# A change to a kernel

A Trainium2 kernel in raw Bass. Each change is traced through the code before it is run; then its result is given, and at the end why.

## The inputs

From the reference program:

~~~python
D_MODEL = 1024
BATCH = 1
SEQ = 512
DEPTH = 2
DEC_BATCH = 8
DEC_SEQ = 1
PAST_LEN = 1024
PAGE_SIZE = 128
N_A_LAYERS = DEPTH // 2
N_B_LAYERS = DEPTH - N_A_LAYERS
A_HEADS = 8
A_DK = D_MODEL // A_HEADS
A_DV = D_MODEL // A_HEADS
CONV_W = 4
CHUNK = 64
A_QKV = 2 * A_HEADS * A_DK + A_HEADS * A_DV
A_IN = A_QKV + A_HEADS * A_DV + 2 * A_HEADS
B_HEADS = 16
B_KV_HEADS = 4
B_HD = D_MODEL // B_HEADS
B_GROUP = B_HEADS // B_KV_HEADS
WINDOW = 128
BLOCK = 128
ROT_DIM = B_HD // 4
ROPE_THETA = 500000.0
D_FF = 2816
N_EXPERTS = 8
TOP_K = 2
D_FF_EXPERT = 1024
N_DENSE = (DEPTH + 1) // 2
N_MOE = DEPTH // 2
EPS = 1e-6
kernel_name = "yoco_gdn_swa_sink_moe_step"
~~~

The reference program's inputs, by name, type and shape:

~~~text
x_prompt: float32 [1, 512, 1024]
x_sample: float32 [8, 1, 1024]
state_conv: float32 [1, 8, 3, 3072]
state_delta: float32 [1, 8, 8, 128, 128]
cache_k_win: float32 [8, 128, 4, 64]
cache_v_win: float32 [8, 128, 4, 64]
a_norm: float32 [1, 1024]
a_w_in: float32 [1, 1024, 4112]
a_conv_w: float32 [1, 4, 3072]
a_A_log: float32 [1, 8]
a_dt_bias: float32 [1, 8]
a_o_norm: float32 [1, 128]
a_w_out: float32 [1, 1024, 1024]
kv_norm: float32 [1024]
w_kv: float32 [1024, 512]
k_norm: float32 [64]
b_norm: float32 [1, 1024]
b_w_q: float32 [1, 1024, 1024]
b_q_norm: float32 [1, 64]
b_sinks: float32 [1, 16]
b_w_o: float32 [1, 1024, 1024]
ffn_norm: float32 [2, 1024]
dense_w_gu: float32 [1, 1024, 5632]
dense_w_down: float32 [1, 2816, 1024]
moe_router: float32 [1, 1024, 8]
moe_router_b: float32 [1, 8]
moe_w_gu: float32 [1, 8, 1024, 2048]
moe_w_down: float32 [1, 8, 1024, 1024]
~~~

## The kernel

This version passes the check below. Parts that the changes do not touch are left out, as marked.

~~~python
from contextlib import ExitStack
import numpy as np
import concourse.bass as bass
from concourse import mybir
F32 = mybir.dt.float32
F32R = mybir.dt.float32r
I32 = mybir.dt.int32
ALU = mybir.AluOpType
ACT = mybir.ActivationFunctionType
AX = mybir.AxisListType.X
ds = bass.ds
D = 1024
KT = D // 128
TP, TS = 512, 8
NT = TP + TS
HALF = NT // 2
AH, DK = 8, 128
NQKV = 3 * AH
# ... lines 19 to 22 left out
NE, FE = 8, 1024
SLOTS = 160
# ... lines 25 to 27 left out
ROUNDS = -(-NT // SLOTS)
BH, BKV, HD = 16, 4, 64
WIN = 128
PAST = 1024
EPS = 1e-6
NEG = -1e30
CHUNK = 2048
CI, CONE, CU, CHALFEYE = (128 * i for i in range(4))
# ... lines 36 to 43 left out
CEXP = CNEW + 8
# ... lines 45 to 55 left out
VA, VKV, VB, VF, VO, VK, VQ = 0, 8, 16, 24, 40, 41, 42
NVEC = 43
# ... lines 58 to 64 left out
    at = i % 64
# ... lines 66 to 112 left out
    def __init__(self, eng, sem, base=0):
        self.eng, self.sem, self.base, self.k = eng, sem, base, 0
    def link(self, ins):
        self.k += 1
        ins.then_inc(self.sem, 1)
        self.eng.wait_ge(self.sem, self.base + self.k)
# ... lines 119 to 122 left out
def split_buffers(nc, ctx, name):
    return [ctx.enter_context(nc.sbuf_tensor(f"{name}_{part}", [128, KT, NT], F32R)) for part in ("hi", "lo")]
def placed(nc, name, shape, dt, at):
    return nc.alloc_sbuf_tensor_at(name, shape, dt, offset=at)
def shared_buffers(nc, ctx):
    c = Core()
    c.base = {}
    def sb(name, shape, dt=F32):
        c.base[name] = -(-nc.sbuf_base // 32) * 32
        return ctx.enter_context(nc.sbuf_tensor(name, shape, dt))
    c.sem = lambda name: nc.alloc_semaphore(name=name)
    c.cst = sb("cst", [128, NEARLY])
    c.vec = sb("vec", [128, NVEC])
    c.h = sb("h", [128, KT, NT])
    c.w_raw = sb("w_raw", [128, 2, CHUNK])
    c.w_hi = sb("w_hi", [128, 2, CHUNK], F32R)
    c.w_lo = sb("w_lo", [128, 2, CHUNK], F32R)
    c.scratch = sb("scratch", [128, 2, NT])
    c.pair = sb("pair", [128, 2, NT])
    c.P = ctx.enter_context(nc.psum_tensor("P", [128, 8, 512], F32))
    c.raw_loaded = [c.sem("raw_loaded0"), c.sem("raw_loaded1")]
    c.hi_done = c.sem("hi_done")
    c.lo_done = c.sem("lo_done")
    return c
def cols(c, at, n=128):
    return c.cst[:, at:at + n] if at < NEARLY else c.late[:, at - NEARLY:at - NEARLY + n]
def slot(c, s):
    return c.P[:, 2 * s:2 * s + 2, 0:HALF]
def halves(ap):
    return ap.rearrange("p (b t) -> p b t", b=2)
def load_chunk(c, sp, number, s, src, wait=True):
# ... lines 154 to 159 left out
    else:
        dst = c.w_raw[:, s, 0:k_tiles * width].rearrange("p (k f) -> p k f", k=k_tiles)
        half = k_tiles // 2
# ... lines 163 to 168 left out
def three_products(nc, out, w_hi, w_lo, x_hi, x_lo, first, last):
    for n, (w, x) in enumerate(((w_hi, x_hi), (w_hi, x_lo), (w_lo, x_hi))):
        for b in range(2):
            ins = nc.tensor.matmul(out[:, b], w, x[:, b * HALF:(b + 1) * HALF],
                                   start=(first and n == 0), stop=(last and n == 2))
    return ins
class Stream:
    def __init__(self, base, n, src):
        assert base % 2 == 0 and n % 2 == 0
        self.base, self.n, self.src = base, n, src
        self.end = base + n
    def number(self, i, j):
        return i * 2 + (self.base + j)
    def start(self, c, sp, wait=True):
# ... lines 183 to 186 left out
    def rest(self, c, sp):
        with sp.Fori(1, self.n // 2) as i:
            for j in range(2):
                load_chunk(c, sp, self.number(i, j), j, self.src(i, j))
    def split_hi(self, nc, c, act, i, j):
        act.wait_ge(c.raw_loaded[j % 2], i * 32 + 32 * ((self.base + j) // 2 + 1))
        nc.scalar.activation(c.w_hi[:, j % 2], c.w_raw[:, j % 2], ACT.Copy).then_inc(c.hi_done, 1)
    def split_lo(self, nc, c, dve, i, j):
        dve.wait_ge(c.hi_done, self.number(i, j) + 1)
        nc.vector.tensor_tensor(c.w_lo[:, j % 2], c.w_raw[:, j % 2], c.w_hi[:, j % 2].bitcast(F32),
                                ALU.subtract).then_inc(c.lo_done, 1)
# ... lines 198 to 207 left out
class Handover:
    def __init__(self, c, name, gain, x, rstd, late):
        self.gain, self.late = gain, late
        self.x_hi, self.x_lo = x
        self.rstd, self.total = rstd, c.scratch[:, 0]
        self.hi_ready, self.lo_ready, self.squared, self.added, self.summed, self.mean_ready, self.root_ready, self.rstd_ready = (
            c.sem(f"{name}_{s}") for s in ("x_hi", "x_lo", "squared", "squares_added", "summed", "mean", "root", "rstd"))
    def factor(self, c, k):
        return c.vec[:, self.gain + k:self.gain + k + 1]
    def high(self, nc, c, act, k):
        nc.scalar.activation(self.x_hi[:, k], c.h[:, k], ACT.Copy, scale=self.factor(c, k)).then_inc(self.hi_ready, 1)
    def low(self, nc, c, dve, k):
        dve.wait_ge(self.hi_ready, k + 1)
        nc.vector.scalar_tensor_tensor(self.x_lo[:, k], c.h[:, k], self.factor(c, k), self.x_hi[:, k].bitcast(F32),
                                       ALU.mult, ALU.subtract).then_inc(self.lo_ready, 1)
    def square(self, nc, c, act, k):
        if k >= 2:
            act.wait_ge(self.added, k - 1)
        nc.scalar.activation(c.pair[:, k % 2], c.h[:, k], ACT.Square).then_inc(self.squared, 1)
    def gather(self, nc, c, pool, k):
        pool.wait_ge(self.squared, k + 1)
        if k == 0:
            nc.gpsimd.tensor_copy(self.total, c.pair[:, 0]).then_inc(self.added, 1)
        else:
            pool.wait_ge(self.added, k)
            nc.gpsimd.tensor_tensor(self.total, self.total, c.pair[:, k % 2], ALU.add).then_inc(self.added, 1)
    def wait_tile(self, c, pe, k):
        pe.wait_ge(self.lo_ready, k + 1)
    def sum_up(self, c, pe, s):
        pe.wait_ge(self.added, KT)
        for b in range(2):
            ins = pe.matmul(slot(c, s)[:, b], cols(c, CONE), self.total[:, b * HALF:(b + 1) * HALF], start=True, stop=True)
        ins.then_inc(self.summed, 1)
    def root(self, nc, act):
        act.wait_ge(self.mean_ready, 1)
        nc.scalar.activation(self.rstd, self.rstd, ACT.Sqrt).then_inc(self.root_ready, 1)
    def finish(self, nc, c, dve, s):
        dve.wait_ge(self.summed, 1)
        nc.vector.tensor_scalar(halves(self.rstd), slot(c, s), 1.0 / D, EPS, ALU.mult, ALU.add).then_inc(self.mean_ready, 1)
# ... lines 247 to 312 stand in the diff
            parts = [(VA, 8, as_rows(io["a_norm"][0])), (VKV, 8, as_rows(io["kv_norm"])),
                     (VB, 8, as_rows(io["b_norm"][0])), (VF, 8, as_rows(io["ffn_norm"][0])),
                     (VF + 8, 8, as_rows(io["ffn_norm"][1])), (VO, 1, io["a_o_norm"])]
# ... lines 316 to 419 stand in the diff
                nc.scalar.activation(L.edge[:, t], u[:, TP:TP + 11], ACT.Copy)
                nc.scalar.activation(L.y[:, t % 3], u[:, 3:3 + NT], ACT.Copy,
                                     scale=L.conv_w[:, 3 * NQKV + t:3 * NQKV + t + 1]).then_inc(y_started, 1)
# ... lines 423 to 430 stand in the diff
                if t % 2:
                    split((t + 3) // 2)
# ... lines 433 to 438 stand in the diff
            act.wait_ge(own_a, 1)
# ... lines 440 to 455 stand in the diff
            def take(t):
                dve.wait_ge(ready, t + 1)
                if t >= 3:
                    dve.wait_ge(convolved, min(t - 2, NQKV))
                if t >= NQKV + 3:
                    dve.wait_ge(z_done, t - NQKV - 2)
# ... lines 462 to 468 stand in the diff
                    ins = nc.vector.scalar_tensor_tensor(y[:, 0:TP], u[:, tap:tap + TP],
                                                         L.conv_w[:, tap * NQKV + t:tap * NQKV + t + 1], y[:, 0:TP], ALU.mult, ALU.add)
# ... lines 471 to 485 stand in the diff
                take(t)
                if t:
                    convolve(t - 1)
                if t % 2:
                    split((t + 3) // 2)
                if t == 1:
# ... lines 492 to 497 stand in the diff
            for t in range(NQKV + 1, 2 * st.n):
                take(t)
                if t % 2:
                    split((t + 3) // 2)
                if t == NQKV + 3:
                    dve.wait_ge(act_step, 3)
                    step.link(nc.vector.scalar_tensor_tensor(t3, t1, 0.0, t2, ALU.max, ALU.add))
                    step.link(nc.vector.tensor_scalar(gb[0:AH, :], t3, L.a_rate[:], -1.0, ALU.mult, ALU.mult))
                    for part, row in ((0, 0), (1, 32)):
                        step.link(nc.vector.tensor_tensor(
                            L.gate_spread[:, part * 64:part * 64 + 64].rearrange("p (h b) -> p h b", b=TS),
                            gb[:, TP:NT].unsqueeze(1).broadcast_to([128, AH, TS]),
                            cols(c, CI + row, AH).unsqueeze(2).broadcast_to([128, AH, TS]), ALU.mult))
def narrow_product(nc, pe, out, w_hi, w_lo, c):
    for k in range(KT):
        ins = three_products(nc, out, w_hi[:, k], w_lo[:, k], c.x_hi[:, k], c.x_lo[:, k], k == 0, k == KT - 1)
    return ins
def head_norm_phase(nc, c, name, tiles, width, rows_buf, mean=True, split=False, picks=None):
    sem = lambda s: c.sem(f"{name}_{s}")
    squared, summed, root, inverse, spread, scaled = (sem(s) for s in
        ("squared", "summed", "root", "inverse", "spread", "scaled"))
    gated, hi_ready = (sem("gated"), sem("hi_ready")) if split else (None, None)
    n, per = len(tiles), 128 // width
    R = n * per
    rows, inv = rows_buf[0:R, 0], rows_buf[0:R, 1]
    def to_rows(t):
        at = (CTALL if per == 1 else CTWIN) + MAXR - per * t
        return cols(c, at, R)
    with nc.Block() as block:
        @block.scalar
        def _(act):
            for t in range(n):
                if t >= 2:
                    act.wait_ge(summed, t - 1)
                nc.scalar.activation(c.pair[:, t % 2], tiles[t][0], ACT.Square).then_inc(squared, 1)
            act.wait_ge(summed, n)
            nc.scalar.activation(halves(rows), slot(c, 0)[0:R], ACT.Sqrt, scale=1.0 / width if mean else 1.0,
                                 bias=c.cst[0:R, CEPS:CEPS + 1]).then_inc(root, 1)
            if split:
                for t in range(n):
                    act.wait_ge(gated, t + 1)
                    nc.scalar.activation(c.x_hi[:, t], tiles[t][0], ACT.Copy).then_inc(hi_ready, 1)
        @block.tensor
        def _(pe):
            for t in range(n):
                pe.wait_ge(squared, t + 1)
# ... lines 544 to 547 left out
            pe.wait_ge(inverse, 1)
# ... lines 549 to 578 left out
HL = AH // 2
# ... lines 580 to 583 left out
        self.at = {who: 0 for who in steps}
# ... lines 585 to 593 left out
def delta_phase(nc, c, io, L, sp_next):
    by_level = lambda *names: [f"{name}{s}" for s in LEVELS for name in names]
    prep, inv, chain = ([Lane(c, f"{what}{g}", steps) for g in range(2)] for what, steps in (
        ("prep", {"pe": ["decay", "k_tok", "kk", "qk", "v_tok", "ssq"],
                  "act": ["e_last", "e_left", "e_tok", "e_row", "k_copy", "e_attn", "sq_k", "root"],
                  "dve": ["left", "diff", "LT", "c", "attn", "VP", "q_dec", "bq"],
                  "pool": ["sq_q", "mask", "LT"]}),
        ("inv", {"pe": ["E1"] + by_level("Y", "XW") + ["Y64", "W64"],
# ... lines 602 to 608 left out
    sem = lambda s: c.sem(f"delta_{s}")
    own, cleared, levelled, stored = (sem(s) for s in ("own", "cleared", "levelled", "stored"))
    edge_turned, edge_read, edge_stored = (sem(f"edge_{s}") for s in ("turned", "read", "stored"))
# ... lines 612 to 615 left out
    L.s_stored, L.stored = s_stored, stored
    gates_pe, gates_dve = sem("gates_pe"), sem("gates_dve")
    ident, ones = cols(c, CI), cols(c, CONE)
    both = (0, 1)
    bank = lambda g, b: c.P[:, 4 * g + b].rearrange("p (h x) -> p h x", h=HL)
    half = lambda g, b, i: c.P[:, 4 * g + b, 256 * i:256 * i + 256].rearrange("p (h x) -> p h x", h=HL)
# ... lines 622 to 635 left out
    S = L.s_state
    Z = L.over_raw
# ... lines 638 to 642 left out
    k_row, v_row, q_mem, junk = (Z[:, 256 * i:256 * i + 256].rearrange("p (k d) -> p k d", k=2) for i in range(4))
# ... lines 644 to 647 left out
    col = lambda i: L.s_col[:, 2 * i:2 * i + 2]
# ... lines 649 to 651 left out
    with nc.Block() as block:
# ... lines 653 to 672 left out
        def _(pool):
            low = pool.to_reg(NEG)
# ... lines 675 to 714 left out
                    chain[g].done(nc.gpsimd.tensor_tensor(big("S", g, n + 1), big("S", g, n), per_head(small("e_last", g, n)), ALU.mult),
                                  "pool", n, "S_dec")
# ... lines 717 to 770 left out
        def _(pe):
            def turn(to, of):
                for h in range(HL):
                    ins = pe.transpose(to[:, h], of[:, h], ident)
                return ins
# ... lines 776 to 1018 left out
        def _(act):
            def copy(to, of, **more):
                return nc.scalar.activation(to, of, ACT.Copy, **more)
# ... lines 1022 to 1355 left out
class Split:
    def __init__(self, c, src):
        self.src, self.hi_ready, self.low_ready = src, c.sem("split_hi_ready"), c.sem("split_low_ready")
    def high(self, nc, c, act, tiles):
        for k in tiles:
            nc.scalar.activation(c.x_hi[:, k], self.src[:, k], ACT.Copy).then_inc(self.hi_ready, 1)
    def wait_tile(self, c, pe, k):
        pe.wait_ge(self.low_ready, k + 1)
    def low(self, nc, c, dve, tiles):
        for k in tiles:
            dve.wait_ge(self.hi_ready, k + 1)
            nc.vector.tensor_tensor(c.x_lo[:, k], self.src[:, k], c.x_hi[:, k].bitcast(F32), ALU.subtract).then_inc(self.low_ready, 1)
def add_to_residual_phase(nc, c, name, st, sp_first, sp_next, split, onward, nxt):
    ready, evacuated, hi_half, lo_half = (c.sem(f"{name}_{s}") for s in ("ready", "evacuated", "first_hi_half", "first_lo_half"))
# ... lines 1370 to 1372 left out
        def _(sp):
            sp_first(sp)
            st.rest(c, sp)
            sp_next(sp)
# ... lines 1377 to 1435 left out
        def _(pool):
            for k in range(KT):
                if k not in onward.late:
                    onward.gather(nc, c, pool, k)
def gate_up_tensor(nc, c, pe, number, at, ready, gate_read, up_read, j, norm=None):
# ... lines 1441 to 1454 left out
    ready, gate_read, up_read, silu_done, f_made, f_hi_ready, f_ready, down_ready, added, late = sems
    rstd = halves(inward.rstd)
# ... lines 1457 to 1459 left out
        def _(sp):
            st_gu.rest(c, sp)
            st_down.start(c, sp)
            st_down.rest(c, sp)
            sp.wait_ge(f_ready, NFF)
            sp.dma_start(c.late[:], io["constants"][:, NEARLY:NCST]).then_inc(late, 16)
            sp_next(sp)
            sp.wait_ge(late, 16)
        @block.gpsimd
        def _(pool):
            for k in inward.late:
                inward.gather(nc, c, pool, k)
            for k in range(KT):
                if k not in onward.late:
                    onward.gather(nc, c, pool, k)
# ... lines 1475 to 1576 left out
        self.hi_done, self.lo_done, self.used = c.sem("moe_hi_done"), c.sem("moe_lo_done"), c.sem("moe_used")
# ... lines 1578 to 1584 left out
        self.at = {what: m for m, what in enumerate(order)}
# ... lines 1586 to 1589 left out
        half = slice(0, FE) if kind == "gate" else slice(FE, 2 * FE)
# ... lines 1591 to 1595 left out
    def split_hi(self, nc, act, r, m):
        s = m % len(self.raw)
        act.wait_ge(self.loaded[s], r * (16 * self.n // len(self.raw)) + 16 * (m // len(self.raw) + 1))
        act.wait_ge(self.used, r * self.n + (m + 3))
        nc.scalar.activation(self.hi[m % 6], self.raw[s], ACT.Copy).then_inc(self.hi_done, 1)
    def split_lo(self, nc, dve, r, m):
        dve.wait_ge(self.hi_done, r * self.n + (m + 1))
        dve.wait_ge(self.used, r * self.n + (m + 3))
        nc.vector.tensor_tensor(self.lo[m % 6], self.raw[m % len(self.raw)], self.hi[m % 6].bitcast(F32),
                                ALU.subtract).then_inc(self.lo_done, 1)
# ... lines 1606 to 1610 left out
def out_and_expert_phase(nc, c, io, L, st, xs, ys):
    sem = lambda s: c.sem(f"moe_{s}")
# ... lines 1613 to 1625 left out
    NB = NCH + 1
# ... lines 1627 to 1634 left out
    x_hi = c.x_hi[:].rearrange("p k t -> p (k t)")
# ... lines 1636 to 1638 left out
    x_lo = c.x_lo[:].rearrange("p k t -> p (k t)").bitcast(F32)
# ... lines 1640 to 1649 left out
    ident = cols(c, CI)
    n_tiles = KT
    lg, one, two, cand, tmp, chosen, past, comb, slots, kept, rel = (L.r_work[:, i] for i in range(11))
    m1, m2, g1, g2, rstd, lo_slot, hi_slot, g_lo, g_hi = (L.r_stat[:, i] for i in range(9))
# ... lines 1654 to 1658 left out
    with nc.Block() as block:
        @block.sync
        def _(sp):
            st.rest(c, sp)
            bound = sp.alloc_register("sp_rounds")
            with sp.Fori(0, bound) as r:
                sp.sem_inc(round_open, 1)
                def store_y(e):
# ... lines 1667 to 1672 left out
                    base = r * (NE * SLOTS) + e * SLOTS
# ... lines 1674 to 1733 left out
        def _(pe):
# ... lines 1735 to 1772 left out
            with pe.Fori(0, bound) as r:
                def index(e, bank, at):
                    pe.wait_ge(picked, r * NE + (e + 1))
                    for first, many, col in ((0, BASE, at), (BASE, OVER, at + 1)):
                        for n, rows in blocks:
                            ins = pe.matmul(c.P[0:many, bank, col:col + 1], L.pick[0:rows, e % 2, n, first:first + many],
                                            cols(c, CTOK + n, 1)[0:rows], start=(n == 0), stop=(n == NCH))
                    ins.then_inc(indexed, 1)
# ... lines 1781 to 1796 left out
                def products(kind, e, p, bank, over, at, hi, lo, extra):
                    pair = (2 * p, 2 * p + 1)
                    def base(used):
                        for t in pair:
                            m = w.at[kind, e, t]
                            w_hi, w_lo = w.hi[m % 6], w.lo[m % 6]
# ... lines 1803 to 1948 left out
        def _(dve):
# ... lines 1950 to 1984 left out
            number = cols(c, CEXP, NE).unsqueeze(1).broadcast_to([128, NB, NE])
# ... lines 1986 to 2130 left out
def project_phase(nc, c, inward, other, st_kv, st_q, sp_next, kv, q):
    ready, evacuated = c.sem("kvq_ready"), c.sem("kvq_evacuated")
# ... lines 2133 to 2137 left out
        def _(sp):
            st_q.start(c, sp)
            st_q.rest(c, sp)
            sp_next(sp)
        @block.gpsimd
        def _(pool):
            for k in inward.late:
                inward.gather(nc, c, pool, k)
# ... lines 2146 to 2164 left out
        def _(act):
            for k in inward.late:
                inward.high(nc, c, act, k)
                inward.square(nc, c, act, k)
            for l in range(n - 1):
                if l:
                    act.wait_ge(ready, 2 * l)
                st, at = streams[l + 1]
                st.split_hi(nc, c, act, 0, at)
                if l == 0:
                    for k in range(KT):
                        other.high(nc, c, act, k)
                    inward.root(nc, act)
        @block.vector
        def _(dve):
            dve.sem_inc(evacuated, 4)
            for k in inward.late:
                inward.low(nc, c, dve, k)
            for l in range(n):
                if l + 1 < n:
                    st, at = streams[l + 1]
                    st.split_lo(nc, c, dve, 0, at)
                if l == 0:
                    for k in range(KT):
                        other.low(nc, c, dve, k)
                    inward.finish(nc, c, dve, 2)
                for t in (2 * l, 2 * l + 1):
                    dve.wait_ge(ready, t + 1)
                    nc.vector.tensor_tensor(halves(out(t)), slot(c, t % 4), halves(inward.rstd), ALU.mult).then_inc(evacuated, 1)
def rotary_phase(nc, c, L):
    sem = lambda s: c.sem(f"rotary_{s}")
    turned, own, done = sem("turned"), sem("own"), sem("done")
# ... lines 2197 to 2200 left out
        def _(pe):
            def product(s, w, x):
                for b in range(2):
                    ins = pe.matmul(slot(c, s)[:, b], w, x[:, b * HALF:(b + 1) * HALF], start=True, stop=True)
                return ins
            for t in range(n_q):
                if t >= 2:
                    pe.wait_ge(done, t - 1)
                product(t % 2, cols(c, CROT), L.q[:, t]).then_inc(turned, 1)
            for kv in range(BKV):
                pe.wait_ge(done, n_q + kv)
                x = L.kv[:, kv // 2]
                product(0, cols(c, CRD0 if kv % 2 == 0 else CRD1), x).then_inc(turned, 1)
                product(1, cols(c, CD0 if kv % 2 == 0 else CD1), x).then_inc(turned, 1)
# ... lines 2215 to 2229 left out
def window_phase(nc, c, io, L):
    sem = lambda s: c.sem(f"window_{s}")
    turned, read, stored = sem("turned"), sem("read"), sem("stored")
    row = lambda ap: ap.rearrange("t h d -> t (h d)")
    with nc.Block() as block:
# ... lines 2235 to 2250 left out
        def _(pe):
            ident = cols(c, CI)
# ... lines 2253 to 2282 left out
def attend_phase(nc, c, L):
    sem = lambda s: c.sem(f"attend_{s}")
    scored, shifted, weighed, divided, turned, placed, summed, out_hi, out_lo, own = (sem(s) for s in
        ("scored", "shifted", "weighed", "divided", "turned", "placed", "summed", "out_hi", "out_lo", "own"))
    N = NCH * BKV
    at = lambda i: (i // BKV, i % BKV)
# ... lines 2289 to 2299 left out
    square = lambda ap: ap.rearrange("p (u t) -> p u t", u=2)
    out = lambda i: c.P[:, 6 + i % 2, 0:256].rearrange("p (t q) -> p t q", t=2)
    with nc.Block() as block:
        @block.tensor
        def _(pe):
# ... lines 2305 to 2313 left out
            def turn(i):
                pe.wait_ge(divided, i + 1)
                if i >= 1:
                    pe.wait_ge(placed, i)
                for g in range(GQ):
                    for k in range(keys(i) // 128):
                        ins = pe.transpose(turned_probs[:, 2 * g + k], probs(i)[:, g, k * 128:(k + 1) * 128], cols(c, CI))
                ins.then_inc(turned, 1)
# ... lines 2322 to 2343 left out
        def _(dve):
# ... lines 2345 to 2357 left out
            def low(i):
                blk, kv = at(i)
                dve.wait_ge(out_hi, i + 1)
                x = (slice(None), slice(2 * kv, 2 * kv + 2), slice(blk * 128, blk * 128 + 128))
                nc.vector.tensor_tensor(c.x_lo[x], out(i), c.x_hi[x].bitcast(F32), ALU.subtract).then_inc(out_lo, 1)
# ... lines 2363 to 2405 left out
def sample_attend_phase(nc, c, L):
    sem = lambda s: c.sem(f"one_{s}")
    pe_step, act_step, own = sem("pe_step"), sem("act_step"), sem("own")
    ident = cols(c, CI)
    qz, kT, sT, sT2, p, st = L.qz, L.k_turned, L.scores_t, L.scores_t2, L.one_probs, L.one_stat
# ... lines 2411 to 2504 left out
def decoder_step(nc, io):
    k_p_n = lambda w: w.rearrange("(k p) n -> p k n", p=128)
    wide = lambda w: (lambda i, j: k_p_n(w)[:, :, ds(i * 512 + j * 256, 256)])
    s_in = Stream(0, (NQKV * 128 + D) // 256, wide(io["a_w_in"][0]))
# ... lines 2509 to 2517 left out
    ys = nc.dram_tensor("expert_out", [ROUNDS * NE * SLOTS, D], F32).ap()
    with ExitStack() as whole:
        c = shared_buffers(nc, whole)
        before = nc.snapshot_sems()
        L = Layer()
        def alloc(ctx, tag="", **shapes):
            return [ctx.enter_context(nc.sbuf_tensor(name + tag, shape, F32R if name.endswith(("_hi", "_lo")) else F32))
                    for name, shape in shapes.items()]
        nothing = lambda sp: None
        with ExitStack() as layer_a:
            start = -(-nc.sbuf_base // 32) * 32
            (L.a_log, L.dt_bias, L.a_rate, L.edge, L.g_tok, L.b_tok, L.G_tok, L.gb_sample, L.levels) = alloc(
                 layer_a, a_log=[AH, 1], dt_bias=[AH, 1], a_rate=[AH, 1], edge=[128, NQKV, 11],
                 g_tok=[128, NCH, AH], b_tok=[128, NCH, AH], G_tok=[128, NCH, AH], gb_sample=[128, 2 * AH * TS],
                 levels=[128, 6, 64])
            def based(name, shape):
                c.base[name] = -(-nc.sbuf_base // 32) * 32
                return layer_a.enter_context(nc.sbuf_tensor(name, shape, F32))
# ... lines 2536 to 2543 left out
            ab_at = gate_at - 3 * KT * 64 * 4
            L.ab_raw, L.ab_hi, L.ab_lo = (placed(nc, name, [128, KT, 64], dt, ab_at + i * KT * 64 * 4)
                                          for i, (name, dt) in enumerate((("ab_raw", F32), ("ab_hi", F32R), ("ab_lo", F32R))))
            L.gate_rows = placed(nc, "gate_rows", [128, NT], F32, gate_at)
            L.gate_spread = placed(nc, "gate_spread", [128, 128], F32, gate_at + 4 * NT)
            L.state_term = placed(nc, "state_term", [128, NQKV, TS], F32, gate_at + 4 * NT + 512)
            L.zeros = placed(nc, "zeros", [128, D], F32, c.base["delta_front"])
            L.token_sums = placed(nc, "token_sums", [128, 5], F32, c.base["z"])
            at = c.base["qkv"]
            L.x_tokens = placed(nc, "x_tokens", [128, 5, D], F32, at)
            L.vector_rows = placed(nc, "vector_rows", [128, 128], F32, at + 20 * D)
            L.conv_rows = placed(nc, "conv_rows", [128, 128], F32, at + 20 * D + 512)
# ... lines 2556 to 2567 stand in the diff
                names = ("ssk", "e_left", "e_last", "e_tok", "c", "c2", "bq", "so")
                L.small_at = {name: HL * i for i, name in enumerate(names)}
                at = c.base["conv_state"]
                L.small = [placed(nc, f"delta_small{g}", [128, 2, HL * len(names)], F32, at + 256 * g) for g in range(2)]
                L.s_decay = placed(nc, "s_decay", [128, AH * TS], F32, at + 512)
                L.s_col = placed(nc, "s_col", [128, 14], F32, at + 768)
                L.over_raw = placed(nc, "over_raw", [128, 2 * CHUNK], F32, c.base["w_raw"])
                assert -(-nc.sbuf_base // 32) * 32 == own_at
                [own] = alloc(ctx, delta_own=[128, 13, 512])
                over = [placed(nc, f"over_{w}", [128, n, 512], F32, c.base[w])
                        for w, n in (("w_hi", 8), ("w_lo", 8), ("scratch", 2), ("pair", 2))]
                pieces = [b[:, i] for b, n in zip([front, own] + over, (2, 13, 8, 8, 2, 2)) for i in range(n)]
# ... lines 2580 to 2616 left out
            def before_dense(sp):
                s_gu.start(c, sp)
                sp.wait_ge(L.s_stored, 16 * AH)
# ... lines 2620 to 2622 left out
        L.router, L.r_bias = alloc(whole, router=[128, KT, NE], r_bias=[128, NE])
# ... lines 2624 to 2638 left out
        with ExitStack() as ctx:
# ... lines 2640 to 2674 left out
            L.index = ctx.enter_context(nc.sbuf_tensor("index", [128, 2 * NE], I32))
# ... lines 2676 to 2686 left out
def kernel(**inputs):
# ... lines 2688 to 2691 left out
    arrays, io = {}, {}
    given = {**inputs, **constants()}
    for name in _INS:
        a = _np.ascontiguousarray(given[name])
        arrays[f"in_{name}_dram"] = a
        io[name] = nc.dram_tensor(f"in_{name}_dram", a.shape, F32, kind="ExternalInput").ap()
    for i, (name, shape) in enumerate(_OUTS):
        io[name] = nc.dram_tensor(f"out_{i}_dram", shape, F32, kind="ExternalOutput").ap()
# ... lines 2700 to 2702 left out
~~~

## The check

Each version is built for the chip and then run in the instruction-level simulator with its race detector on. The run must end, and the outputs must be finite and agree with the reference within bounds. A version can fail by a data race, a semaphore race, a deadlock, NaN or inf, wrong values, a read of memory that it has not written, or a refusal by the build. The simulator fills memory that was never written with NaN and refuses most reads of bytes that still belong to an earlier tile.

## Change 1, to the kernel above

~~~diff
--- before.py
+++ after.py
@@ -247,66 +247,116 @@
         dve.wait_ge(self.root_ready, 1)
         nc.vector.reciprocal(self.rstd, self.rstd).then_inc(self.rstd_ready, 1)
         dve.wait_ge(self.rstd_ready, 1)
-def load_phase(nc, c, io, L, st):
-    xt, rows, crow, srow, junk = L.x_tokens, L.vector_rows, L.conv_rows, L.state_rows, L.square_junk
-    in_c, in_v, in_s = c.sem("in_constants"), c.sem("in_vectors"), c.sem("in_state")
+def load_and_project_phase(nc, c, io, inward, st, L, ys):
+    xt, rows, crow, srow, junk, r = L.x_tokens, L.vector_rows, L.conv_rows, L.state_rows, L.square_junk, L.token_sums
+    in_c, in_s, in_w = c.sem("in_constants"), c.sem("in_state"), c.sem("in_conv_weights")
+    in_v, in_h = c.sem("in_gains"), c.sem("in_head_rows")
     in_x = [c.sem(f"in_tokens{t}") for t in range(5)]
-    turned, by_act, by_dve, other, taken = (c.sem(f"load_{s}") for s in ("turned", "by_act", "by_dve", "other", "taken"))
+    turned, small_turned, small_read, by_act, by_dve = (c.sem(f"load_{s}") for s in
+        ("turned", "small_turned", "small_read", "by_act", "by_dve"))
     cleared, squared, mean, root, inverse = (c.sem(f"load_{s}") for s in ("cleared", "squared", "mean", "root", "inverse"))
-    ab_cleared, L.ab_loaded = c.sem("gate_cleared"), c.sem("gate_loaded")
-    on_act = (1, 3, 5)
-    on_dve = (0, 2, 4, 6, 7)
+    state_turned, state_read, spread, spread_read, hi_half, lo_half = (c.sem(f"load_{s}") for s in
+        ("state_turned", "state_read", "spread", "spread_read", "hi_half", "lo_half"))
+    ab_cleared, ab_loaded = c.sem("gate_cleared"), c.sem("gate_loaded")
+    sem = lambda s: c.sem(f"in_{s}")
+    ready, evacuated, y_started, convolved, silu_done, z_done, own = (sem(s) for s in
+        ("ready", "evacuated", "y_started", "convolved", "silu_done", "z_done", "own"))
+    zeros, zeroed = sem("zeros"), sem("zeroed")
+    ab_hi_ready, ab_lo_ready, ab_ready, ab_taken, own_a, act_step, dve_step = (c.sem(f"gate_{s}") for s in
+        ("hi_ready", "lo_ready", "ready", "taken", "own_scalar", "act_step", "dve_step"))
+    gb, rstd = L.gate_rows, L.rstd_in
+    ab = c.pair[0:40, 0]
+    t1, t2, t3 = c.pair[0:AH, 0], c.pair[0:AH, 1], c.scratch[0:AH, 0]
     ident = cols(c, CI)
-    r = L.token_sums
+    on_act = (1, 3, 5, 7)
+    half = [(slice(None), 0, slice(i * CHUNK // 2, (i + 1) * CHUNK // 2)) for i in range(2)]
     with nc.Block() as block:
         @block.gpsimd
         def _(pool):
             nc.gpsimd.memset(r[:], 0.0).then_inc(cleared, 1)
             nc.gpsimd.memset(L.ab_raw[:], 0.0).then_inc(ab_cleared, 1)
             nc.gpsimd.memset(L.gate_rows[:], 0.0)
+            nc.gpsimd.memset(L.zeros[:], 0.0).then_inc(zeros, 1)
+            pool.wait_ge(zeros, 1)
+            for i in range(ROUNDS * NE * SLOTS // 128):
+                pool.wait_ge(convolved, i // 2 + 1)
+                pool.dma_start(ys[i * 128:(i + 1) * 128], L.zeros[:]).then_inc(zeroed, 16)
+            pool.wait_ge(zeroed, ROUNDS * NE * SLOTS // 8)
         @block.sync
         def _(sp):
             sp.dma_start(c.cst[:], io["constants"][:, 0:NEARLY]).then_inc(in_c, 16)
+            sp.dma_start(xt[0:TS, 4], io["x_sample"].rearrange("b s d -> (b s) d")).then_inc(in_x[4], 16)
             for t in range(4):
                 sp.dma_start(xt[:, t], io["x_prompt"][0, t * 128:(t + 1) * 128]).then_inc(in_x[t], 16)
-            sp.dma_start(xt[0:TS, 4], io["x_sample"].rearrange("b s d -> (b s) d")).then_inc(in_x[4], 16)
             st.start(c, sp, wait=False)
             w_in = io["a_w_in"][0].rearrange("(k p) n -> p k n", p=128)
             sp.wait_ge(ab_cleared, 1)
             for at, col in ((0, NQKV * 128 + D), (32, NQKV * 128 + D + AH)):
-                sp.dma_start(L.ab_raw[:, :, at:at + AH], w_in[:, :, col:col + AH]).then_inc(L.ab_loaded, 16)
+                sp.dma_start(L.ab_raw[:, :, at:at + AH], w_in[:, :, col:col + AH]).then_inc(ab_loaded, 16)
+            st.rest(c, sp)
         @block.tensor
         def _(pe):
-            pe.wait_ge(in_c, 16)
-            for t in range(4):
+            def turn(t):
                 pe.wait_ge(in_x[t], 16)
                 for k in range(KT):
+                    if t == 3 and k < 3:
+                        pe.wait_ge(small_read, k + 1)
                     ins = pe.transpose(c.P[:, k, t * 128:(t + 1) * 128], xt[:, t, k * 128:(k + 1) * 128], ident)
                     if t == 3:
                         ins.then_inc(turned, 1)
+            pe.wait_ge(in_c, 16)
             pe.wait_ge(in_x[4], 16)
-            pe.wait_ge(by_dve, 1)
             for k in range(KT):
-                ins = pe.transpose(c.P[:, 0, k * TS:(k + 1) * TS], xt[0:TS, 4, k * 128:(k + 1) * 128], ident[0:TS, 0:TS])
-            ins.then_inc(other, 1)
-            pe.wait_ge(in_v, 16 * 13)
-            pe.wait_ge(by_act, 1)
-            pe.transpose(c.P[:, 1, 0:NVEC], rows[0:NVEC, :], ident[0:NVEC, 0:NVEC]).then_inc(other, 1)
-            pe.wait_ge(by_dve, 2)
-            pe.transpose(c.P[:, 2, 0:96], crow[0:96, :], ident[0:96, 0:96]).then_inc(other, 1)
-            pe.wait_ge(in_s, 16)
-            pe.wait_ge(by_act, 3)
-            pe.wait_ge(by_dve, 3)
-            for m in range(NQKV):
-                ins = pe.transpose(c.P[:, 3 + m // AH, (m % AH) * 24:(m % AH) * 24 + 24],
-                                   srow[:, m * 128:(m + 1) * 128], ident[0:24, 0:24])
-            ins.then_inc(other, 1)
-            pe.wait_ge(inverse, 1)
-            pe.wait_ge(by_dve, 5)
-            for t in range(4):
-                pe.matmul(c.P[:, 6, t * 128:(t + 1) * 128], r[:, t:t + 1].broadcast_to([128, 128]), ident, start=True, stop=True)
-            pe.matmul(c.P[:, 7, 0:TS], r[0:TS, 4:5].broadcast_to([TS, 128]), ident[0:TS, 0:TS], start=True, stop=True)\
-                .then_inc(other, 1)
+                ins = pe.transpose(c.P[:, 0, 384 + k * TS:384 + (k + 1) * TS], xt[0:TS, 4, k * 128:(k + 1) * 128], ident[0:TS, 0:TS])
+            ins.then_inc(small_turned, 1)
+            turn(0)
+            turn(1)
+            pe.wait_ge(in_v, 16 * 6)
+            pe.wait_ge(in_h, 16 * 4)
+            pe.transpose(c.P[:, 1, 384:384 + NVEC], rows[0:NVEC, :], ident[0:NVEC, 0:NVEC]).then_inc(small_turned, 1)
+            turn(2)
+            pe.wait_ge(in_w, 16)
+            pe.transpose(c.P[:, 2, 384:480], crow[0:96, :], ident[0:96, 0:96]).then_inc(small_turned, 1)
+            turn(3)
+            for t in range(2 * st.n):
+                l = t // 2
+                if t % 2 == 0 and l:
+                    pe.wait_ge(c.lo_done, st.number(0, l) + 1)
+                if t == 0:
+                    pe.wait_ge(lo_half, 1)
+                    pe.wait_ge(by_dve, 1)
+                    pe.wait_ge(by_act, 1)
+                if t == 1:
+                    pe.wait_ge(by_dve, KT - len(on_act))
+                    pe.wait_ge(by_act, len(on_act))
+                    pe.wait_ge(in_s, 16)
+                    for m in range(NQKV):
+                        ins = pe.transpose(c.P[:, 4 + m // 12, m % 12 * 24:m % 12 * 24 + 24], srow[:, m * 128:(m + 1) * 128],
+                                           ident[0:24, 0:24])
+                    ins.then_inc(state_turned, 1)
+                    pe.wait_ge(inverse, 1)
+                    for n in range(4):
+                        pe.matmul(c.P[:, 6, n * 128:(n + 1) * 128], r[:, n:n + 1].broadcast_to([128, 128]), ident, start=True, stop=True)
+                    pe.matmul(c.P[:, 7, 0:TS], r[0:TS, 4:5].broadcast_to([TS, 128]), ident[0:TS, 0:TS], start=True, stop=True)\
+                        .then_inc(spread, 1)
+                if t == 2:
+                    pe.wait_ge(state_read, 1)
+                    pe.wait_ge(spread_read, 1)
+                    pe.wait_ge(ab_lo_ready, 1)
+                    narrow_product(nc, pe, slot(c, 3)[0:64], L.ab_hi, L.ab_lo, c).then_inc(ab_ready, 1)
+                if t == 3:
+                    pe.wait_ge(ab_taken, 1)
+                if t >= 4:
+                    pe.wait_ge(evacuated, t - 3)
+                for k in range(KT):
+                    if t == 0:
+                        if k == KT // 2:
+                            pe.wait_ge(c.lo_done, st.number(0, 0) + 1)
+                        inward.wait_tile(c, pe, k)
+                    at = k * 256 + t % 2 * 128
+                    ins = three_products(nc, slot(c, t % 4), c.w_hi[:, l % 2, at:at + 128], c.w_lo[:, l % 2, at:at + 128],
+                                         c.x_hi[:, k], c.x_lo[:, k], k == 0, k == KT - 1)
+                ins.then_inc(ready, 1)
         @block.scalar
         def _(act):
             as_rows = lambda v: v.rearrange("(k p) -> k p", p=128)
@@ -316,104 +366,25 @@
             for at, n, src in parts:
                 act.dma_start(rows[at:at + n, :], src).then_inc(in_v, 16)
             for at, v in ((VK, io["k_norm"].rearrange("(a d) -> a d", a=1)), (VQ, io["b_q_norm"])):
-                for half in range(2):
-                    act.dma_start(rows[at:at + 1, half * HD:(half + 1) * HD], v).then_inc(in_v, 16)
-            act.dma_start(crow[0:96, :], io["a_conv_w"][0].rearrange("j (m p) -> (j m) p", p=128)).then_inc(in_v, 16)
-            act.dma_start(L.a_log[:], io["a_A_log"].rearrange("a h -> h a")).then_inc(in_v, 16)
-            act.dma_start(L.dt_bias[:], io["a_dt_bias"].rearrange("a h -> h a")).then_inc(in_v, 16)
+                for part in range(2):
+                    act.dma_start(rows[at:at + 1, part * HD:(part + 1) * HD], v).then_inc(in_h, 16)
+            act.dma_start(crow[0:96, :], io["a_conv_w"][0].rearrange("j (m p) -> (j m) p", p=128)).then_inc(in_w, 16)
             act.dma_start(srow[:], io["state_conv"][0].rearrange("b j f -> (b j) f")).then_inc(in_s, 16)
-            act.wait_ge(cleared, 1)
-            for t in range(5):
+            act.dma_start(L.a_log[:], io["a_A_log"].rearrange("a h -> h a")).then_inc(in_s, 16)
+            act.dma_start(L.dt_bias[:], io["a_dt_bias"].rearrange("a h -> h a")).then_inc(in_s, 16)
+            def square(t):
                 n = 128 if t < 4 else TS
                 act.wait_ge(in_x[t], 16)
                 if t >= 2:
                     act.wait_ge(squared, t - 1)
                 nc.scalar.activation(junk[0:n, t % 2], xt[0:n, t], ACT.Square, accum_out=r[0:n, t:t + 1]).then_inc(squared, 1)
-            act.wait_ge(mean, 1)
-            nc.scalar.activation(r[:], r[:], ACT.Sqrt).then_inc(root, 1)
-            for k in on_act:
-                act.wait_ge(turned, k + 1)
-                nc.scalar.activation(c.h[:, k, 0:TP], c.P[:, k], ACT.Copy).then_inc(by_act, 1)
-            st.split_hi(nc, c, act, 0, 0)
-        @block.vector
-        def _(dve):
-            def copy(k):
-                dve.wait_ge(turned, k + 1)
-                nc.vector.tensor_copy(c.h[:, k, 0:TP], c.P[:, k]).then_inc(by_dve, 1)
-            dve.wait_ge(squared, 5)
-            nc.vector.tensor_scalar(r[:], r[:], 1.0 / D, EPS, ALU.mult, ALU.add).then_inc(mean, 1)
-            for k in on_dve[:2]:
-                copy(k)
-            dve.wait_ge(root, 1)
-            nc.vector.reciprocal(r[:], r[:]).then_inc(inverse, 1)
-            for k in on_dve[2:]:
-                copy(k)
-            dve.wait_ge(other, 1)
-            nc.vector.tensor_copy(c.h[:, :, TP:NT], c.P[:, 0, 0:KT * TS].rearrange("p (k t) -> p k t", k=KT))
-            dve.wait_ge(other, 2)
-            nc.vector.tensor_copy(c.vec[:], c.P[:, 1, 0:NVEC])
-            dve.wait_ge(other, 3)
-            nc.vector.tensor_copy(L.conv_w[:], c.P[:, 2, 0:96])
-            st.split_lo(nc, c, dve, 0, 0)
-            dve.wait_ge(other, 4)
-            for part in range(3):
-                nc.vector.tensor_copy(L.conv_state[:, part * AH:(part + 1) * AH],
-                                      c.P[:, 3 + part, 0:192].rearrange("p (m r) -> p m r", m=AH))
-            dve.wait_ge(other, 5)
-            nc.vector.tensor_copy(L.rstd_in[:, 0:TP], c.P[:, 6])
-            nc.vector.tensor_copy(L.rstd_in[:, TP:NT], c.P[:, 7, 0:TS])
-def project_in_phase(nc, c, inward, st, L, ys):
-    sem = lambda s: c.sem(f"in_{s}")
-    ready, evacuated, y_started, convolved, silu_done, z_done, own = (sem(s) for s in
-        ("ready", "evacuated", "y_started", "convolved", "silu_done", "z_done", "own"))
-    zeros, cleared = sem("zeros"), sem("cleared")
-    ab_hi_ready, ab_lo_ready, ab_ready, ab_taken, own_a, act_step, dve_step = (c.sem(f"gate_{s}") for s in
-        ("hi_ready", "lo_ready", "ready", "taken", "own_scalar", "act_step", "dve_step"))
-    gb, rstd = L.gate_rows, L.rstd_in
-    ab = c.pair[0:40, 0]
-    t1, t2, t3 = c.pair[0:AH, 0], c.pair[0:AH, 1], c.scratch[0:AH, 0]
-    with nc.Block() as block:
-        @block.gpsimd
-        def _(pool):
-            nc.gpsimd.memset(L.zeros[:], 0.0).then_inc(zeros, 1)
-            pool.wait_ge(zeros, 1)
-            for i in range(ROUNDS * NE * SLOTS // 128):
-                pool.wait_ge(convolved, i // 2 + 1)
-                pool.dma_start(ys[i * 128:(i + 1) * 128], L.zeros[:]).then_inc(cleared, 16)
-            pool.wait_ge(cleared, ROUNDS * NE * SLOTS // 8)
-        @block.sync
-        def _(sp):
-            st.rest(c, sp)
-        @block.tensor
-        def _(pe):
-            for t in range(2 * st.n):
-                l = t // 2
-                if t % 2 == 0:
-                    pe.wait_ge(c.lo_done, st.number(0, l) + 1)
-                if t == 2:
-                    pe.wait_ge(ab_lo_ready, 1)
-                    narrow_product(nc, pe, slot(c, 3)[0:64], L.ab_hi, L.ab_lo, c).then_inc(ab_ready, 1)
-                if t == 3:
-                    pe.wait_ge(ab_taken, 1)
-                pe.wait_ge(evacuated, t + 1)
-                for k in range(KT):
-                    if t == 0:
-                        inward.wait_tile(c, pe, k)
-                    at = k * 256 + t % 2 * 128
-                    ins = three_products(nc, slot(c, t % 4), c.w_hi[:, l % 2, at:at + 128], c.w_lo[:, l % 2, at:at + 128],
-                                         c.x_hi[:, k], c.x_lo[:, k], k == 0, k == KT - 1)
-                ins.then_inc(ready, 1)
-        @block.scalar
-        def _(act):
-            for k in range(KT):
-                inward.high(nc, c, act, k)
             def split(l):
                 if l < st.n:
                     if l > 1:
                         act.wait_ge(ready, 2 * l - 2)
                     st.split_hi(nc, c, act, 0, l)
             def start_convolution(t):
-                act.wait_ge(evacuated, t + 5)
+                act.wait_ge(evacuated, t + 1)
                 if t >= 3:
                     act.wait_ge(silu_done, t - 2)
                 u = L.u[:, t % 3]
@@ -423,8 +394,29 @@
             def silu(t):
                 act.wait_ge(convolved, t + 1)
                 nc.scalar.activation(L.qkv[:, t], L.y[:, t % 3], ACT.Silu).then_inc(silu_done, 1)
+            act.wait_ge(cleared, 1)
+            for t in range(3):
+                square(t)
+            act.wait_ge(small_read, 2)
+            for k in range(KT):
+                if k in on_act:
+                    act.wait_ge(turned, k + 1)
+                    nc.scalar.activation(c.h[:, k, 0:TP], c.P[:, k], ACT.Copy).then_inc(by_act, 1)
+                    act.wait_ge(by_act, on_act.index(k) + 1)
+                else:
+                    act.wait_ge(by_dve, k // 2 + 1)
+                inward.high(nc, c, act, k)
+                if k == 1:
+                    act.wait_ge(c.raw_loaded[0], 32)
+                    nc.scalar.activation(c.w_hi[half[0]], c.w_raw[half[0]], ACT.Copy).then_inc(hi_half, 1)
+                if k == 2:
+                    nc.scalar.activation(c.w_hi[half[1]], c.w_raw[half[1]], ACT.Copy).then_inc(c.hi_done, 1)
+            square(3)
+            square(4)
+            act.wait_ge(mean, 1)
+            nc.scalar.activation(r[:], r[:], ACT.Sqrt).then_inc(root, 1)
             split(1)
-            act.wait_ge(L.ab_loaded, 32)
+            act.wait_ge(ab_loaded, 32)
             nc.scalar.activation(L.ab_hi[:], L.ab_raw[:], ACT.Copy).then_inc(ab_hi_ready, 1)
             for t in range(NQKV):
                 start_convolution(t)
@@ -433,6 +425,7 @@
                 if t:
                     silu(t - 1)
             nc.scalar.activation(gb[32:40, :], ab[32:40], ACT.Sigmoid).then_inc(act_step, 1)
+            act.wait_ge(in_s, 48)
             nc.scalar.activation(L.a_rate[:], L.a_log[:], ACT.Exp).then_inc(act_step, 1)
             act.wait_ge(dve_step, 3)
             nc.scalar.activation(t2, t2, ACT.Exp).then_inc(own_a, 1)
@@ -440,16 +433,13 @@
             nc.scalar.activation(t2, t2, ACT.Ln, bias=1.0).then_inc(act_step, 1)
             silu(NQKV - 1)
             for t in range(NQKV, 2 * st.n):
-                act.wait_ge(evacuated, t + 5)
+                act.wait_ge(evacuated, t + 1)
                 if t % 2:
                     split((t + 3) // 2)
                 nc.scalar.activation(L.z[:, t - NQKV], L.u[:, t % 3, 3:3 + NT], ACT.Silu).then_inc(z_done, 1)
         @block.vector
         def _(dve):
-            dve.sem_inc(evacuated, 4)
             nc.vector.memset(L.u[:, :, 0:3], 0.0)
-            for k in range(KT):
-                inward.low(nc, c, dve, k)
             def split(l):
                 if l < st.n:
                     st.split_lo(nc, c, dve, 0, l)
@@ -462,7 +452,7 @@
                 nc.vector.tensor_tensor(halves(L.u[:, t % 3, 3:3 + NT]), slot(c, t % 4), halves(rstd), ALU.mult).then_inc(evacuated, 1)
             def convolve(t):
                 u, y = L.u[:, t % 3], L.y[:, t % 3]
-                dve.wait_ge(evacuated, t + 5)
+                dve.wait_ge(evacuated, t + 1)
                 dve.wait_ge(y_started, t + 1)
                 nc.vector.tensor_tensor(y[:, TP:NT], y[:, TP:NT], L.from_state[:, t], ALU.add)
                 for tap in (2, 1, 0):
@@ -471,15 +461,49 @@
                     if tap:
                         chain.link(ins)
                 ins.then_inc(convolved, 1)
+            dve.wait_ge(small_turned, 1)
+            nc.vector.tensor_copy(c.h[:, :, TP:NT], c.P[:, 0, 384:448].rearrange("p (k t) -> p k t", k=KT)).then_inc(small_read, 1)
+            dve.wait_ge(small_turned, 2)
+            nc.vector.tensor_copy(c.vec[:], c.P[:, 1, 384:384 + NVEC]).then_inc(small_read, 1)
+            dve.wait_ge(small_turned, 3)
+            nc.vector.tensor_copy(L.conv_w[:], c.P[:, 2, 384:480]).then_inc(small_read, 1)
+            dve.wait_ge(small_read, 3)
+            for k in range(KT):
+                if k not in on_act:
+                    dve.wait_ge(turned, k + 1)
+                    nc.vector.tensor_copy(c.h[:, k, 0:TP], c.P[:, k]).then_inc(by_dve, 1)
+                    dve.wait_ge(by_dve, k // 2 + 1)
+                if k == 2:
+                    dve.wait_ge(hi_half, 1)
+                    nc.vector.tensor_tensor(c.w_lo[half[0]], c.w_raw[half[0]], c.w_hi[half[0]].bitcast(F32), ALU.subtract)\
+                        .then_inc(lo_half, 1)
+                if k >= 1:
+                    inward.low(nc, c, dve, k - 1)
+                if k == 5:
+                    dve.wait_ge(c.hi_done, st.base + 1)
+                    nc.vector.tensor_tensor(c.w_lo[half[1]], c.w_raw[half[1]], c.w_hi[half[1]].bitcast(F32), ALU.subtract)\
+                        .then_inc(c.lo_done, 1)
+            inward.low(nc, c, dve, KT - 1)
+            dve.wait_ge(squared, 5)
+            nc.vector.tensor_scalar(r[:], r[:], 1.0 / D, EPS, ALU.mult, ALU.add).then_inc(mean, 1)
+            dve.wait_ge(root, 1)
+            nc.vector.reciprocal(r[:], r[:]).then_inc(inverse, 1)
             split(1)
+            dve.wait_ge(state_turned, 1)
+            nc.vector.tensor_copy(L.conv_state[:].rearrange("p (a m) r -> p a (m r)", a=2), c.P[:, 4:6, 0:288]).then_inc(state_read, 1)
+            dve.wait_ge(spread, 1)
+            nc.vector.tensor_copy(L.rstd_in[:, 0:TP], c.P[:, 6])
+            nc.vector.tensor_copy(L.rstd_in[:, TP:NT], c.P[:, 7, 0:TS]).then_inc(spread_read, 1)
             dve.wait_ge(ab_hi_ready, 1)
             nc.vector.tensor_tensor(L.ab_lo[:], L.ab_raw[:], L.ab_hi[:].bitcast(F32), ALU.subtract).then_inc(ab_lo_ready, 1)
+            dve.wait_ge(spread_read, 1)
+            dve.wait_ge(state_read, 1)
             sw = lambda j: L.conv_w[:, j * NQKV:(j + 1) * NQKV].unsqueeze(2).broadcast_to([128, NQKV, TS])
-            rows = L.conv_state[:].rearrange("p m (b j) -> p m b j", j=3)
+            state = L.conv_state[:].rearrange("p m (b j) -> p m b j", j=3)
             chain = Chain(dve, own)
-            chain.link(nc.vector.tensor_tensor(L.from_state[:], rows[:, :, :, 0], sw(0), ALU.mult))
+            chain.link(nc.vector.tensor_tensor(L.from_state[:], state[:, :, :, 0], sw(0), ALU.mult))
             for j in (1, 2):
-                chain.link(nc.vector.tensor_tensor(L.state_term[:], rows[:, :, :, j], sw(j), ALU.mult))
+                chain.link(nc.vector.tensor_tensor(L.state_term[:], state[:, :, :, j], sw(j), ALU.mult))
                 chain.link(nc.vector.tensor_tensor(L.from_state[:], L.from_state[:], L.state_term[:], ALU.add))
             step = Chain(dve, dve_step)
             for t in range(NQKV + 1):
@@ -492,6 +516,7 @@
                     dve.wait_ge(ab_ready, 1)
                     nc.vector.tensor_tensor(halves(ab), slot(c, 3)[0:40], halves(rstd[0:40]), ALU.mult).then_inc(ab_taken, 1)
                     dve.wait_ge(ab_taken, 1)
+                    dve.wait_ge(in_s, 48)
                     step.link(nc.vector.tensor_scalar(t1, t1, L.dt_bias[:], None, ALU.add))
                     step.link(nc.vector.tensor_scalar(t2, t1, -1.0, None, ALU.mult))
                     step.link(nc.vector.tensor_tensor(t2, t2, t1, ALU.min))
@@ -2556,12 +2581,11 @@
             L.state_rows = placed(nc, "state_rows", [TS * 3, NQKV * 128], F32, at + 20 * D + 1024)
             L.square_junk = placed(nc, "square_junk", [128, 2, D], F32, at + 33 * D)
             L.rstd_in = c.scratch[:, 1]
-            load_phase(nc, c, io, L, s_in)
             with ExitStack() as ctx:
                 c.x_hi, c.x_lo = split_buffers(nc, ctx, "xa")
                 with ExitStack() as inner:
                     L.u, L.y, L.from_state = alloc(inner, u=[128, 3, 3 + NT], y=[128, 3, NT], from_state=[128, NQKV, TS])
-                    project_in_phase(nc, c, Handover(c, "in", VA, (c.x_hi, c.x_lo), None, range(KT)), s_in, L, ys)
+                    load_and_project_phase(nc, c, io, Handover(c, "in", VA, (c.x_hi, c.x_lo), None, range(KT)), s_in, L, ys)
                     assert nc.sbuf_base <= ab_at
             with ExitStack() as ctx:
                 [L.s_state] = alloc(layer_a, s_state=[128, AH * TS, 128])
~~~

### Trace

1. The hunks, in order.
- Hunk 1 merges `load_phase` and `project_in_phase` into one block. It renames or adds semaphores (`in_gains`, `in_head_rows`, `in_conv_weights`, `small_turned`, `small_read`, `state_turned`, `spread`, `hi_half`, `lo_half`) and moves the pool memset of `zeros` and the `ys` stores. Small transposes now go to columns 384 and up of banks 0, 1 and 2, and the state transposes to banks 4 and 5.
- Hunk 2 regroups the ACT DMAs: six on `in_v`, four on `in_h`, one on `in_w`, three on `in_s`. The `evacuated` offset goes from `t + 5` to `t + 1`.
- Hunk 3 interleaves squares, copies of `c.h`, `inward.high` and the two halves of chunk 0 on ACT.
- Hunks 4 and 5 add the `in_s` wait of 48 on ACT and drop `dve.sem_inc(evacuated, 4)`.
- Hunks 6 to 8 reorder DVE: small reads, tile copies, `low`, half splits, statistics, state and spread. DVE also gains an `in_s` wait of 48.
- Hunk 9 replaces the two calls with one.

2. Placed memory. `x_tokens` takes bytes 0 to 20D of `qkv`, the two row buffers reach 20D + 1024, `state_rows` (12288 bytes = 12D) reaches 33D, and `square_junk` reaches 41D = 41984. `L.qkv` now fills in the same block. Can `silu(0)` overwrite rows still being read? It waits `convolved` 1. DVE produces that only after `dve.wait_ge(state_turned, 1)`, and PE signals that after every `xt`, `rows`, `crow` and `srow` transpose. `token_sums` sits in `z`, whose first write follows the spread as well. This closes.

3. The `evacuated` count. The 4 starting credits are gone. PE waits `t - 3` for t >= 4: at t = 4 it needs 1, the evacuation of slot 0; at t = 63 it would need 60, the same distance of four. ACT and DVE wait `t + 1` for tile t. The shift is consistent.

4. Chunk 0 in halves. A half is 1024 columns, and `at = k*256 + ...` stays inside it for k = 0..3. PE waits `lo_half` 1 before k = 0 and `lo_done` 1 at k = 4. ACT waits `raw_loaded[0]` 32, then increments `hi_half` and later `hi_done`. DVE waits `hi_half` at k = 2 and `hi_done` 1 at k = 5. Each half is written before PE reads it.

5. Is there a cycle between ACT and DVE? DVE at k = 1 runs `low(0)`, which needs `high(0)`; that needs `by_dve` 1, already given at k = 0. At k = 2 DVE copies tile 2 and then waits `hi_half`, which ACT gives after `high(1)`; that follows ACT's own copy 1. At k = 5 it needs `hi_done`, given after `high(2)`, with `by_dve` 2 given at k = 2. After the last trip `low(7)` needs `high(7)`, which follows ACT's own copy 7. ACT then runs `square(3)` and `square(4)`, so `squared` reaches 5 and `mean`, `root`, `inverse` follow in turn. No cycle shows.

6. Statistics. `square(2)` reuses `junk[:, 0]` after `squared` 1, and `square(3)` reuses `junk[:, 1]` after `squared` 2. DVE touches `r` after all five, ACT's root waits `mean`, and PE waits `inverse`. Closed.

7. PSUM banks of the products. t = 0 uses banks 0 and 1 after `by_dve` 1 and `by_act` 1, the copies of tiles 0 and 1. t = 1 waits for all four of each count before banks 2 and 3 and the state and spread in banks 4 to 7. t = 2 waits `state_read` and `spread_read` before slots 2 and 3. State columns: 12 tiles × 24 = 288 per bank, matching `c.P[:, 4:6, 0:288]`. Closed.

8. Small transposes. The byte ranges are guarded: `turn(3)` waits `small_read` k + 1 before writing columns 384:512 of banks 0, 1 and 2. By bank the ordering is weaker. After `small_turned` 2, DVE reads `c.P[:, 1, 384:384 + NVEC]` while `turn(2)` may write `c.P[:, 1, 256:384]`; only `in_x[2]` gates it. The same holds for `turn(0)` against the sample read in bank 0. The Trainium skill's page on PSUM says that a TensorE write and a VectorE read of one bank and quadrant at the same time collide even at disjoint columns. Nothing orders these two, so this is an exposure that depends on timing; the bytes themselves never overlap.

9. The regrouped input DMAs. `in_v` carries six and PE waits 16 * 6; `in_h` carries four and the wait is 16 * 4; `in_w` carries one and the wait is 16; `ab_loaded` carries two and the wait is 32. Each of these waits is the full total.

10. `in_s` differs. ACT issues three DMAs on it without a wait between them: `srow[:]`, then `L.a_log[:]`, then `L.dt_bias[:]`, each `.then_inc(in_s, 16)`, total 48. ACT and DVE wait 48. PE, before reading `srow[:, m * 128:(m + 1) * 128]`, still has `pe.wait_ge(in_s, 16)`. Does 16 mean that `srow` has landed?

11. The Trainium skill's DMA page says that completion is not FIFO per issuing engine, and that a DMA using k engines on the hardware path has 16 − k of its increments posted at once. It warns explicitly against two DMAs in flight sharing one semaphore. `a_log` and `dt_bias` write only 8 partitions with one element each, so k is at most 8 and at least 8 of each DMA's increments can arrive at once. Those two alone can supply 16 while the 24 rows of `srow` (3072 floats each) are still landing. No earlier PE wait covers `srow`: the `in_w` and `in_v` waits concern other transfers.

12. Could a later line order it anyway? `in_s` 48 is waited on by ACT after the convolution loop and by DVE at t = 1, both later than PE's state transposes. So nothing orders all of `srow` before the PE read. The wait of 16 can be met by different increments, whatever the timing turns out to be. In the code before the change `in_s` carried the `srow` DMA alone, so its 16 was exact.

13. Remaining places. `a_log` and `dt_bias` reads follow the waits of 48. `c.vec` is read by ACT after `small_read` 2 and by DVE after 3. The pool memset of `zeros` precedes its DMAs through `zeros` 1. No operand is newly illegal: the new two-bank DVE read has one PSUM input, and the other new DVE operands are in SBUF.

14. Ranking. The `in_s` wait of 16 against a total of 48 is a fault of the semaphore's structure on every schedule. The bank sharing in step 8 comes earlier in program order but depends on whether the accesses meet in time. A stale `srow` read would follow from the same `in_s` wait. The forecast is a semaphore race at `pe.wait_ge(in_s, 16)`, with the bank conflict as the second possibility.

Verdict before the run: it fails with a semaphore race (chance of passing: 6 in 100).

### Result

The version failed with a data race.

~~~text
PsumBankConflict: PSUM bank conflict (core 0): PE WRITE(P) and the earlier DVE READ(P) both use PSUM bank 0, partitions 0-31, and nothing orders them: the earlier instruction is DVE instruction #2 and engine PE is only synchronized with DVE instructions through #0.
Prior Instruction I-2205 : DVE TensorCopy wait:S[load_small_turned]>=1 out=[dt.float32@h_set+512:[[4160, 128], [520, 8], [1, 8]]] in=[dt.float32@P_set+384:[[4096, 128], [1, 64]]]  update:S[load_small_read]++1
Current Instruction I-212 :  PE Matmult wait:S[in_tokens0]>=16 out=[dt.float32@P_set:[[4096, 128], [1, 128]]] in=[dt.float32@cst_set:[[512, 128], [1, 128]], dt.float32@x_tokens_57_set:[[5120, 128], [1, 128]]] start_tensor_calc=True stop_tensor_calc=True is_transpose=True tile_size=(128, 128) tile_position=(0, 0) 
  Fil
~~~

## Trying a fix

Step 8 found this: PE I-212, `turn(0)` at k = 0, meets DVE I-2205 (P+384) in bank 0. Bank 1 shares it; both need `small_read` before the write. Also mended: step 10's `in_s` wait, and the `gate_rows` memset, which no semaphore orders before `gb` is written.

~~~diff
--- before.py
+++ after.py
@@ -274,7 +274,7 @@
         @block.gpsimd
         def _(pool):
+            nc.gpsimd.memset(L.gate_rows[:], 0.0)
             nc.gpsimd.memset(r[:], 0.0).then_inc(cleared, 1)
             nc.gpsimd.memset(L.ab_raw[:], 0.0).then_inc(ab_cleared, 1)
-            nc.gpsimd.memset(L.gate_rows[:], 0.0)
             nc.gpsimd.memset(L.zeros[:], 0.0).then_inc(zeros, 1)
             pool.wait_ge(zeros, 1)
@@ -300,5 +300,5 @@
                 pe.wait_ge(in_x[t], 16)
                 for k in range(KT):
-                    if t == 3 and k < 3:
+                    if (t, k) in ((0, 0), (2, 1), (3, 2)):
                         pe.wait_ge(small_read, k + 1)
                     ins = pe.transpose(c.P[:, k, t * 128:(t + 1) * 128], xt[:, t, k * 128:(k + 1) * 128], ident)
@@ -330,5 +330,5 @@
                     pe.wait_ge(by_dve, KT - len(on_act))
                     pe.wait_ge(by_act, len(on_act))
-                    pe.wait_ge(in_s, 16)
+                    pe.wait_ge(in_s, 48)
                     for m in range(NQKV):
                         ins = pe.transpose(c.P[:, 4 + m // 12, m % 12 * 24:m % 12 * 24 + 24], srow[:, m * 128:(m + 1) * 128],
~~~

PE now waits `small_read` 1, 2 and 3 before its first later write to banks 0, 1 and 2. Each DVE read needs only a `small_turned` already given, so no cycle arises. The 48 counts all three DMAs, which ACT issues without waiting for PE. `cleared` now follows the `gate_rows` memset and reaches ACT and, through `squared`, DVE. The remaining risk is another ordering that the old block boundary supplied, perhaps in left-out lines; a pass is likelier. Chance of passing: 80 in 100.

The patched version passed the check.

The run confirms that the three `small_read` waits, with the other two edits, pass; the patched version was not run on a chip. The waits cure the conflict, but `turn(0)` now starts after DVE's sample read, and `turn(2)` from k = 1 on after the gains read, so those overlaps are given up. `in_s` 48 also holds PE for `a_log` and `dt_bias`, more order than `srow` needs. Neither that edit nor the moved memset was tested alone.

## Why change 1 failed

The rule that decides the case: a TensorE write and a VectorE read of one PSUM bank and quadrant conflict, even at disjoint columns, when nothing orders them, as the message says; the Trainium skill's PSUM page has such a pair collide when the two come at the same time. Before the change each small transpose came after the tile copy of its bank, and nothing wrote banks 0, 1 and 2 again before the block ended.

By that page a chip would be harmed if the two overlapped in time: `PSUM_COLLISION` and mostly wrong data for the reader. Not run on a chip.

The trace in hindsight. Step 8 found the pair: "The same holds for `turn(0)` against the sample read in bank 0", and said that nothing orders it. The failure lies in step 14, which ranked it second because it "depends on whether the accesses meet in time". The stated race detector, the missing `small_read` wait at t = 0 and step 14's own "earlier in program order" called for a data race as the forecast.

Steps 10 to 12 stand: the increments of `a_log` and `dt_bias` are ordered neither after PE's wait of 16 nor after those of `srow`. Whether the checker objects to that wait alone was not run; the patched version waits 48.

The trace passed over the `gate_rows` memset. The old block boundary ordered it before `gb` is written; in the merged block no semaphore did. The patched version puts it before the memset that gives `cleared`. No run shows whether the checker objects to this either.

Step 13 is false where it says that the other new DVE operands are in SBUF: the copies from `c.P[:, 0, 384:448]`, `c.P[:, 1, 384:384 + NVEC]` and `c.P[:, 2, 384:480]` also read PSUM, though each takes only one PSUM input. Step 3 names a tile that does not exist: `st.n` is (24 × 128 + 1024) / 256 = 16, so `range(2 * st.n)` ends at t = 31, which needs 28, and not at t = 63; the distance of four still holds.

To carry over. When a change packs small results into spare columns of a PSUM bank that is still being filled, check that semaphores order every two accesses of different engines to that bank and quadrant, whatever their columns, and rank an unordered pair as a failure without asking whether the two would meet in time.
